# A change to a kernel

A Trainium2 kernel in Tile. Each change is traced through the code before it is run; then its result is given, and at the end why.

## The inputs

From the reference program:

~~~python
D_MODEL = 1024
BATCH = 1
SEQ = 1024
DEPTH = 2
CHUNK = 64
LEFT_CHUNKS = 8
BAND = LEFT_CHUNKS + 1
ATTN_HEAD_DIM = 64
ATTN_HEADS = D_MODEL // ATTN_HEAD_DIM
MAX_REL = 256
DN_HEAD_DIM = 128
DN_HEADS = D_MODEL // DN_HEAD_DIM
DN_WIDTH = DN_HEADS * DN_HEAD_DIM
CONV_K = 4
D_FF = 4 * D_MODEL
EPS = 1e-6
N_MIXERS = 2
N_ATTN_LAYERS = (DEPTH + 1) // 2
N_DN_LAYERS = DEPTH // 2
kernel_name = "hybrid_chunk_attn_gated_deltanet_encoder"
_drawn_inputs = setup_inputs
def setup_inputs(seed: int = 0) -> dict:
    key = jax.random.key(seed)
    ks = jax.random.split(key, 18)
    f32 = jnp.float32
    def nrm(k, shape, fan_in, gain=1.0):
        return jax.random.normal(k, shape, f32) * (gain * fan_in ** -0.5)
    def gains(k, shape):
        return 1.0 + 0.02 * jax.random.normal(k, shape, f32)
    NA, NB = N_ATTN_LAYERS, N_DN_LAYERS
    x = jax.random.normal(ks[0], (BATCH, SEQ, D_MODEL), f32)
    attn_norm = gains(ks[1], (NA, D_MODEL))
    attn_w_qkv = nrm(ks[2], (NA, D_MODEL, 3 * D_MODEL), D_MODEL)
    attn_rel_bias = 0.1 * jax.random.normal(ks[3], (NA, ATTN_HEADS, 2 * MAX_REL + 1), f32)
    attn_w_o = nrm(ks[4], (NA, D_MODEL, D_MODEL), D_MODEL)
    dn_norm = gains(ks[5], (NB, D_MODEL))
    dn_w_in = nrm(ks[6], (NB, D_MODEL, 4 * DN_WIDTH + 2 * DN_HEADS), D_MODEL)
    dn_conv_w = nrm(ks[7], (NB, CONV_K, 3 * DN_WIDTH), CONV_K)
    dn_a_log = jnp.log(jax.random.uniform(ks[8], (NB, DN_HEADS), f32, 1.0, 16.0))
    dt = jnp.exp(jax.random.uniform(ks[9], (NB, DN_HEADS), f32,
                                    math.log(1e-3), math.log(1e-1)))
    dn_dt_bias = dt + jnp.log(-jnp.expm1(-dt))
    dn_head_norm = gains(ks[10], (NB, DN_HEAD_DIM))
    dn_w_o = nrm(ks[11], (NB, DN_WIDTH, D_MODEL), DN_WIDTH)
    mlp_norm = gains(ks[12], (DEPTH, D_MODEL))
    mlp_w_up = nrm(ks[13], (DEPTH, D_MODEL, D_FF), D_MODEL)
    mlp_w_down = nrm(ks[14], (DEPTH, D_FF, D_MODEL), D_FF, gain=0.5)
    final_norm = gains(ks[15], (D_MODEL,))
    return {"x": x, "attn_norm": attn_norm, "attn_w_qkv": attn_w_qkv,
            "attn_rel_bias": attn_rel_bias, "attn_w_o": attn_w_o,
            "dn_norm": dn_norm, "dn_w_in": dn_w_in, "dn_conv_w": dn_conv_w,
            "dn_a_log": dn_a_log, "dn_dt_bias": dn_dt_bias, "dn_head_norm": dn_head_norm,
            "dn_w_o": dn_w_o, "mlp_norm": mlp_norm, "mlp_w_up": mlp_w_up,
            "mlp_w_down": mlp_w_down, "final_norm": final_norm}
def setup_inputs(seed=0):
    import zlib
    import numpy as np
    out = dict(_drawn_inputs(seed))
    spreads = {}
    factors = {'attn_norm': 8.0,
     'attn_rel_bias': 5.131,
     'dn_norm': 3.475,
     'dn_head_norm': 16.223,
     'mlp_norm': 3.303,
     'final_norm': 8.173}
    for name, (base, spread) in spreads.items():
        noise = np.random.default_rng([zlib.crc32(name.encode()), seed]).standard_normal(out[name].shape)
        drawn = base * np.exp(spread * noise) if base else spread * noise
        out[name] = __import__('jax').numpy.asarray(drawn.astype(out[name].dtype))
    for name, factor in factors.items():
        out[name] = (out[name] * factor).astype(out[name].dtype)
    return out
~~~

## The kernel

This version passes the check below. Parts that the changes do not touch are left out, as marked.

~~~python
from contextlib import ExitStack
import concourse.bass as bass
import concourse.tile as tile
from concourse import mybir
from concourse.masks import make_identity
F32 = mybir.dt.float32
F32R = mybir.dt.float32r
I32 = mybir.dt.int32
AF = mybir.ActivationFunctionType
ALU = mybir.AluOpType
AX = mybir.AxisListType
PSUM = bass.MemoryType.PSUM
DRAM = bass.MemoryType.DRAM
P = 128
D = 1024
S = 1024
KT = D // P
HB = 512
BIG = 1.0e30
EPS = 1e-6
# ... lines 21 to 32 left out
RINGS = {"pt": 2, "po": 2, "sp": 1, "pr": 6, "bias": 3, "thi": 4, "tlo": 3, "oh": 1, "ot": 2}
# ... lines 34 to 39 left out
        self.gens, self.slots = list(gens), slots
        self.total, self.done, self.at, self.n = sum(n for _, n in gens), 0, 0, len(gens)
# ... lines 42 to 58 left out
    def tile(self, *args, tag, **more):
        return (self.first if tag in self.tags else self.second).tile(*args, tag=tag, **more)
# ... lines 61 to 65 left out
G = {'u_first':64,'u_second':1,'u_other':0,'u_last':0, 'm_order': 8, 'load': 2.0, 'dload': 2.0, 'dload0': 2.0, 'att0': 3, 'att1': 2, 'att2': 0.5, 'att3': 1, 'att4': 1, 'att5': 0.7, 'att6': 0.6, 'abias': 5, 'aw': 6, 'arl': 4, 'dn_scans': 0, 'dn_decays': 2, 'dn_blocks': 3, 'dn_solves': 0.5, 'dn_inverses': 2, 'dn_prep_values': 4, 'dn_prep_queries': 5, 'dn_loads': 2, 'dn_outs': 7, 'dw': 8, 'drl': 6, 'dgates': 0.5, 'devac': 1, 'dkeys': 4, 'sl_gates': 5.1, 'sl_load': 3.2, 'sl_solve': 9.0, 'sl_inv': 5.0, 'sl_inv2': 3.0, 'sl_u12': 3.0, 'sl_keys': 2.6, 'sl_bias': 3.0, 'sl_kdup': 2.5, 'sl_front': 0.3, 'sl_split': 0.3, 'sl_out': 0.3, 'sl_od': 2.5, 'sl_arl': 1.0, 'sl_drl': 1.0, 'c_pe': 0.3, 'c_other': 0.15, 'c_small': 0.12}
class Clock:
    def __init__(self):
        self.at = {"tensor": 0.0, "vector": 0.0, "scalar": 0.0, "gpsimd": 0.0}
        self.end, self.by, self.table = 0.0, None, None
    @property
    def now(self):
        return self.at["tensor"]
    def load(self, engines):
        return max(self.at[e] for e in engines) - self.now
# ... lines 76 to 102 left out
        if self.by not in (None, engine):
# ... lines 104 to 106 left out
        self.at[engine] = start + self.cost(engine, op, args, more)
        self.end, self.by = max(self.end, self.at[engine] + (G["c_pe"] if engine == "tensor" else G["c_other"])), engine
# ... lines 109 to 112 left out
        self.end, self.by = self.now, None
class Engine:
    def __init__(self, clock, name, real):
        self.clock, self.name, self.real = clock, name, real
    def __getattr__(self, op):
        call = getattr(self.real, op)
        def timed(*args, **more):
            if "dma" not in op:
                self.clock.spend(self.name, op, args, more)
            return call(*args, **more)
# ... lines 123 to 132 left out
        self.priority, self.steps, self.ready = priority, steps, 0.0
        self.engines = ENGINES.get(steps.__name__, ("vector", "scalar"))
class Ring:
    def __init__(self, n, new):
        self.n, self.new, self.held = n, new, []
    def ready(self, now, k=1):
        more = len(self.held) + k - self.n
        return all(t is not None and t <= now for _, t in self.held[:max(more, 0)])
    def take(self):
        if len(self.held) == self.n:
            self.held.pop(0)
        self.held.append([self.new(), None])
        return self.held[-1][0]
    def give(self, tile, t):
        for h in self.held:
            if h[0] is tile:
                h[1] = t
class Trunk:
    def __init__(self, ctx, tc, a, phases=5):
        self.tc, self.nc, self.a = tc, tc.nc, a
        nc = self.nc
        self.const = ctx.enter_context(tc.tile_pool(name="const", bufs=1))
        self.wp = ctx.enter_context(tc.tile_pool(name="wp", bufs=2))
        self.hp = ctx.enter_context(tc.tile_pool(name="hp", bufs=1))
        self.sm = ctx.enter_context(tc.tile_pool(name="sm", bufs=2))
        self.dr = ctx.enter_context(tc.tile_pool(name="dr", bufs=1, space=DRAM))
        self.np = ctx.enter_context(tc.tile_pool(name="np", bufs=1))
        self.acc = ctx.enter_context(tc.tile_pool(name="acc", bufs=2, space=PSUM))
# ... lines 161 to 163 left out
        self.ident = self.const.tile([P, P], F32, name="ident")
        make_identity(nc, self.ident)
        self.ones = self.const.tile([P, 1], F32, name="ones")
        nc.vector.memset(self.ones, 1.0)
        self.norms = self.const.tile([P, 5, KT], F32, name="norms")
        nc.scalar.dma_start(self.norms, a["norms"])
        self.const.tile([P, 16], F32, name="room1", tag="room1")
        self.sm.tile([P, 24], F32, name="room2", tag="room2", bufs=1)
    def nm(self, s):
        self.n += 1
        return f"{s}_{self.n}"
# ... lines 175 to 177 left out
    def load_w(self, src):
        raw = self.wp.tile([P, KT, P], F32, name=self.nm("wraw"), tag="wraw")
        self.wq.dma_start(raw, src)
        hi = self.wp.tile([P, KT, P], F32R, name=self.nm("whi"), tag="whi")
        lo = self.wp.tile([P, KT, P], F32R, name=self.nm("wlo"), tag="wlo")
        self.nc.scalar.activation(hi, raw, AF.Copy)
        self.nc.vector.tensor_tensor(lo, raw, hi.bitcast(F32), ALU.subtract)
        return hi, lo
    def mtile(self, src, rhs, evac):
        for _ in self.mtile_steps(src, rhs, evac):
            pass
    def mtile_steps(self, src, rhs, evac, halves=(0, 1)):
        hi, lo = self.load_w(src)
# ... lines 191 to 197 left out
    def bank(self):
        return self.acc.tile([P, HB], F32, name=self.nm("acc"), tag="acc")
    def nt(self):
        return self.np.tile([P, HB], F32, name=self.nm("nt"), tag="nt", bufs=3)
    def products(self, ps, hi, lo, rhs, h, k0=0, k1=KT):
        nc = self.nc
        for k in range(k0, k1):
            xh, xl = rhs[k][h]
            nc.tensor.matmul(ps, hi[:, k], xh, start=(k == 0), stop=False)
            nc.tensor.matmul(ps, hi[:, k], xl, start=False, stop=False)
            nc.tensor.matmul(ps, lo[:, k], xh, start=False, stop=(k == KT - 1))
    def rsqrt(self, v, n):
        for _ in self.rsqrt_steps(v, n):
            pass
        return self.got
    def rsqrt_steps(self, v, n, who=""):
        nc = self.nc
        sm = self.d1 if who else self.sm
        t = sm.tile([P, n], I32, name=self.nm("rt"), tag="rt" + who, bufs=2)
        y = sm.tile([P, n], F32, name=self.nm("ry"), tag="ry" + who, bufs=4)
        u = sm.tile([P, n], F32, name=self.nm("ru"), tag="ru" + who, bufs=2)
        nc.vector.tensor_single_scalar(t, v.bitcast(I32), 1, ALU.logical_shift_right)
        yield
        nc.vector.tensor_scalar(y.bitcast(I32), t, -1.0, float(0x5F3759DF), ALU.mult, ALU.add)
        yield
        c = 0.375**0.5
        for last in range(2):
            nc.vector.tensor_tensor(u, y, y, ALU.mult)
            yield
            nc.vector.scalar_tensor_tensor(u, u, -0.5 if last else c, v, ALU.mult, ALU.mult)
            yield
            if not last:
                nc.vector.scalar_tensor_tensor(u, u, -1.25 / c, u, ALU.add, ALU.mult)
                yield
            nc.vector.scalar_tensor_tensor(y, u, 1.5 if last else 1.875, y, ALU.add, ALU.mult)
            yield
        self.got = y
    def inv_rms(self, h, s, aux, square=False):
        nc = self.nc
        n = HB // P
        ps = aux()
        for t in range(n):
            nc.tensor.matmul(ps[:, t : t + 1], s[:, t * P : (t + 1) * P], self.ones, start=True, stop=True)
        v = self.sm.tile([P, n], F32, name=self.nm("rv"), tag="rv")
        nc.vector.tensor_scalar(v, ps[:, :n], 1.0 / D, EPS, ALU.mult, ALU.add)
        r = self.rsqrt(v, n)
        if square:
            r2 = self.sm.tile([P, n], F32, name=self.nm("r2"), tag="r2")
            nc.vector.tensor_tensor(r2, r, r, ALU.mult)
            r = r2
        return r
    def inv_rms2(self, sums):
        nc = self.nc
        ps = self.aux()
# ... lines 252 to 254 left out
        v = self.sm.tile([P, 8], F32, name=self.nm("rv"), tag="rv")
# ... lines 256 to 258 left out
    def row_bcast(self, col, dst, aux):
        nc = self.nc
        ps = aux()
        n = col.shape[-1]
        for t in range(n):
            c = col[:, t : t + 1].broadcast_to([P, P])
            nc.tensor.matmul(ps[:, t * P : (t + 1) * P], c, self.ident, start=True, stop=True)
        if dst is not None:
            nc.scalar.activation(dst, ps[:, : n * P], AF.Copy)
        return ps[:, : n * P]
    def square_sum(self, x, k, h, s, tmp):
        nc = self.nc
        c = slice(h * HB, (h + 1) * HB)
        if k == 0:
            nc.scalar.activation(s, x[:, c], AF.Square)
            return
        q = tmp()
        nc.scalar.activation(q, x[:, c], AF.Square)
        nc.vector.tensor_tensor(s, s, q, ALU.add)
    def scale_split(self, x, w, part):
        nc = self.nc
        hi, lo = part
        nc.scalar.activation(hi, x, AF.Copy, scale=w)
        nc.vector.scalar_tensor_tensor(lo, x, w, hi.bitcast(F32), ALU.mult, ALU.subtract)
    def ap_bank(self):
        return self.ap.tile([P, HB], F32, name=self.nm("aux"), tag="aux")
    def sqt(self):
        return self.ap.tile([P, HB], F32, name=self.nm("sqt"), tag="sqt")
    def ssum(self):
        s = self.np.tile([P, S], F32, name=self.nm("ssum"), tag="ssum")
        return s[:, :HB], s[:, HB:]
    def new_R(self):
        return self.np.tile([P, S], F32, name=self.nm("R"), tag="R")
    def prep(self, which):
        rhs, sums = self.hi_lo(), self.ssum()
        first = [True, True]
        def part(x, k, h):
            w = self.norms[:, which, k : k + 1]
            hi, lo = rhs[k][h]
            self.nc.scalar.activation(hi, x, AF.Copy, scale=w)
            more = self.square_add(x, sums[h], first, h, k % 2 == 1)
# ... lines 300 to 303 left out
        def finish():
            R = self.new_R()
            for _ in self.inv_rms2(sums):
                pass
            yield
            for h in range(2):
                self.row_bcast(self.got[:, 4 * h : 4 * h + 4], R[:, h * HB : (h + 1) * HB], self.aux)
            yield R
        return rhs, part, finish()
    def square_add(self, x, s, first, h, vector):
        nc = self.nc
        q = s if first[h] else (self.sqt() if vector else self.nt())[:, : x.shape[-1]]
        nc.scalar.activation(q, x, AF.Square)
# ... lines 317 to 321 left out
    def square_step(self, x, k, s, tmp):
        nc = self.nc
        if k == 0:
            nc.scalar.activation(s, x, AF.Square)
            return
        q = tmp()
        nc.scalar.activation(q, x, AF.Square)
        nc.vector.tensor_tensor(s, s, q, ALU.add)
    def final_norm(self, out):
        nc = self.nc
        sums, R = self.ssum(), []
        first = [True, True]
        def part(x, h, c, pool=False):
            more = self.square_add(x, sums[h][:, c], first, h, not pool)
# ... lines 336 to 338 left out
        def rest(xs, c, order, scaled, room=(), bank=None):
            ps = self.aux()
            n = (c.stop - c.start) // P
            for t in range(n):
                h, u = divmod(c.start + t * P, HB)
                nc.tensor.matmul(ps[:, t : t + 1], sums[h][:, u : u + P], self.ones, start=True, stop=True)
            yield
            v = self.sm.tile([P, n], F32, name=self.nm("rv"), tag="rv" if c.stop < S else "r2")
            nc.vector.tensor_scalar(v, ps[:, :n], 1.0 / D, EPS, ALU.mult, ALU.add)
            yield
            yield from self.rsqrt_steps(v, n)
            if not R:
                R.append(self.new_R())
            r = R[0][:, c]
            rp = self.row_bcast(self.got, r, bank or self.aux)
# ... lines 354 to 356 left out
            for k in order:
                x = xs[k][:, c]
# ... lines 359 to 363 left out
                else:
                    nc.vector.scalar_tensor_tensor(y, x, self.norms[:, 4, k : k + 1], rp, ALU.mult, ALU.mult)
# ... lines 366 to 371 left out
    def prep_up(self, xs, which, pool, xpool, spill):
# ... lines 373 to 375 left out
        sums = self.ssum()
        t1, t2, t3, t4 = [], [], [], []
        diffs = {"t1": t1, "t2": t2, "t3": t3, "t4": t4}
        def squares(k, h):
            self.square_step(xs[k][:, h * HB : (h + 1) * HB], k, sums[h], self.sqt)
        def tile_done(k):
            w = self.norms[:, which, k : k + 1]
            x0, x1 = xs[k][:, :HB], xs[k][:, HB:]
            self.scale_split(x0, w, ops["11" if k < 4 else "21"][k % 4])
            squares(k, 0)
            yield
            if k >= 4:
                self.scale_split(x1, w, ops["22"][k % 4])
            squares(k, 1)
            nc.scalar.dma_start(spill[k], xs[k])
            yield
            if k < 4:
# ... lines 393 to 396 left out
                t1.append(x0)
                yield
                return
            b12, d1 = xs[k - 4][:, HB:], t1[k - 4]
            nc.vector.scalar_tensor_tensor(b12, x1, w, b12, ALU.mult, ALU.subtract)
            t3.append(b12)
            y0, y1 = x0, x1
            if k == KT - 1:
                y0, y1 = (xpool.tile([P, HB], F32, name=self.nm("t"), tag=t) for t in ("r", "q1"))
            nc.vector.scalar_tensor_tensor(y1, x1, w, d1, ALU.mult, ALU.subtract)
            t2.append(y1)
            yield
            nc.vector.scalar_tensor_tensor(y0, x0, w, y1, ALU.mult, ALU.subtract)
            t4.append(y0)
            yield
        def put(t, j, pool):
            hi, lo = ops[t][j]
            self.high(hi, diffs[t][j])
            self.low(lo, diffs[t][j], hi, pool)
        def finish():
            hp = self.hi_lo()
            for t, (b, h) in {"t2": (0, 0), "t1": (4, 0), "t3": (0, 1), "t4": (4, 1)}.items():
                ops[t] = [hp[b + j][h] for j in range(4)]
            put("t2", 0, False)
            put("t2", 1, False)
            yield
            put("t2", 2, False)
            yield
            put("t2", 3, False)
            yield
            r = self.inv_rms2(sums)
            next(r)
            for j in range(4):
                put("t1", j, False)
                for _ in range(3):
                    next(r, None)
            for _ in r:
                pass
            yield
            for j in range(4):
                put("t3", j, False)
            yield
            R = self.new_R()
            for h in range(2):
                self.row_bcast(self.got[:, 4 * h : 4 * h + 4], R[:, h * HB : (h + 1) * HB], (self.aux, self.sqt)[h])
            yield R
            for j in range(4):
                put("t4", j, False)
            yield
        return ops, tile_done, finish()
    def hi_lo(self):
        return [[self.part(self.hp, f"{k}{h}") for h in range(2)] for k in range(KT)]
    def part(self, pool, tag):
        t = pool.tile([P, S], F32R, name=self.nm("xs"), tag=f"x{tag}")
        return t[:, :HB], t[:, HB:]
    def attention(self):
        nc, tc, a = self.nc, self.tc, self.a
        self.od = self.dr.tile([KT, P, S], F32, name="od")
        with ExitStack() as es:
            rhs, R = self.hi_lo(), self.new_R()
# ... lines 457 to 474 stand in the diff
                "acc": Ring(2, self.bank), "nt": Ring(3, self.nt), "pt": Ring(RINGS["pt"], ring("pt")),
                "po": Ring(RINGS["po"], ring("po")), "sp": Ring(RINGS["sp"], ring("sp", 2 * HB)),
                "pr": Ring(RINGS["pr"], ring("pr", 640, pb)), "bias": Ring(RINGS["bias"], ring("bias", 640, pb)),
# ... lines 478 to 498 stand in the diff
            late = [(c, p, (1,)) for n, c in enumerate("kqv") if n >= LATE.get(p, 3)]
# ... lines 500 to 507 stand in the diff
        raw, panel = {}, {}
        def fetch(n):
            if n < len(jobs):
                c, p, halves = jobs[n]
                raw[n] = self.wp.tile([P, KT, P], F32, name=self.nm("wraw"), tag="wraw")
                src = self.a["w_oa"][p] if c == "o" else self.a["w_qkv"][KT * "qkv".index(c) + p]
                nc.sync.dma_start(raw[n], src)
        def weights(n):
            hi = self.wp.tile([P, KT, P], F32R, name=self.nm("whi"), tag="whi")
            lo = self.wp.tile([P, KT, P], F32R, name=self.nm("wlo"), tag="wlo")
            panel[n] = hi, lo
            for s in (slice(0, 4), slice(4, 8)):
                self.high(hi[:, s], raw[n][:, s])
                yield
                self.low(lo[:, s], raw[n][:, s], hi[:, s], True)
                yield
            fetch(n + 2)
# ... lines 525 to 533 stand in the diff
        self.add(G["att2"], self.attn_values())
        self.queue = []
        for h in range(2):
# ... lines 537 to 560 stand in the diff
                self.mark("dense")
        self.finish_tasks()
        return self.orhs
    def out_ahead(self, m, hi, lo, needs):
        ps = self.dense_bank()
        for k in range(KT):
            while any(self.done.get(x, 1e9) > self.clock.now for x in needs[k]):
                self.idle()
            xh, xl = self.orhs[k][0]
            for n, (w, x) in enumerate(((hi, xh), (hi, xl), (lo, xh))):
                self.nc.tensor.matmul(ps, w[:, k], x, start=(k == n == 0), stop=(k == KT - 1 and n == 2))
                self.turn()
        self.started[m] = ps, (hi, lo)
    def place(self, c, p, hd=0):
        key = c, p, hd
        if key not in self.heads:
            pool = self.pp[p % 2]
            if c == "V":
                self.heads[key] = pool.tile([P, S // P, 2, P], F32R, name=self.nm("V"), tag="V", bufs=1)
# ... lines 580 to 591 stand in the diff
        halves = [(hd, slice(hd * 64, hd * 64 + 64), slice(64 - hd * 64, 128 - hd * 64)) for hd in range(2)]
        if c == "q":
            for hd, own, oth in halves:
                nc.scalar.activation(self.place("q", p, hd)[own, s], t[own], AF.Copy, scale=-0.125)
            yield
            for hd, own, oth in halves:
                q = self.place("q", p, hd)
                nc.vector.scalar_tensor_tensor(q[oth, s], t[own], -0.125, q[own, s].bitcast(F32), ALU.mult, ALU.subtract)
            self.give("nt", t)
            yield
        elif c == "k":
            for hd, own, oth in halves:
                self.high(self.place("khi", p, hd)[own, s], t[own])
            yield
            for hd, own, oth in halves:
                hi, lo = self.place("khi", p, hd), self.place("klo", p, hd)
                self.low(lo[own, s], t[own], hi[own, s], True)
                nc.sync.dma_start(hi[oth, s].bitcast(F32), hi[own, s].bitcast(F32))
                yield
                nc.sync.dma_start(lo[oth, s].bitcast(F32), lo[own, s].bitcast(F32))
            self.give("nt", t)
            yield from self.sleep(G["sl_kdup"])
        else:
            V = self.place("V", p)
            tp = yield from self.take("pt")
            pt = tp.rearrange("p (t h d) -> p t h d", t=4, h=2)
            for n in range(4):
                nc.tensor.transpose(pt[:, n].rearrange("p h d -> p (h d)"), t[:, n * P : (n + 1) * P], self.ident)
            self.give("nt", t)
            yield
            hi, lo = V[:, 4 * h : 4 * h + 4, :, 0:64], V[:, 4 * h : 4 * h + 4, :, 64:128]
            self.high(hi, pt)
            yield
            self.low(lo, pt, hi)
            self.give("pt", tp)
            yield
        self.mark(c, p, h)
    def attn_groups(self):
        for p in range(KT):
            if p in LATE:
# ... lines 632 to 634 left out
    def attn_biases(self):
        nc = self.nc
        for head in range(2 * KT):
            b = yield from self.take("bias")
            nc.sync.dma_start(b, self.a["rel"][head])
            yield from self.sleep(G["sl_bias"])
            nc.scalar.activation(b, b, AF.Copy, scale=-1.0)
# ... lines 642 to 645 left out
            self.mark("bias", head)
            yield
    def attn_fronts(self):
        nc = self.nc
        tiles = [(n, *g, i) for n, g in enumerate(self.attn_groups()) for i in range(2)]
        last = {(p, hd): (n, i) for n, p, hd, t0, i in tiles}
        self.probs = {}
        for n, p, hd, t0, i in tiles:
# ... lines 654 to 656 left out
            pr = yield from self.take("pr")
            sp2 = yield from self.take("sp")
# ... lines 659 to 662 left out
            sp = sp2.rearrange("p (c w) -> p c w", c=2)
            q, khi, klo = (self.place(c, p, hd) for c in ("q", "khi", "klo"))
            qs = q[:, t * P : (t + 1) * P]
            for c in range(size // w):
                ks = slice(k0 * P + c * w, k0 * P + (c + 1) * w)
                nc.tensor.matmul(sp[:, c, :w], qs, khi[:, ks], start=True, stop=False)
                nc.tensor.matmul(sp[:, c, :w], qs, klo[:, ks], start=False, stop=True)
            self.add(G["att4"], self.attn_front(n, p, hd, i, size, w, sp2, sp, pr, k0, last[p, hd] == (n, i)))
            yield
    def attn_front(self, n, p, hd, i, size, w, sp2, sp, pr, k0, last):
        nc = self.nc
        yield from self.sleep(G["sl_front"])
        m = self.sm.tile([P, 1], F32, name=self.nm("mx"), tag="mx", bufs=5)
# ... lines 676 to 678 left out
        nc.vector.tensor_tensor_reduce(
            cut(pr[:, :size]), sp[:, : size // w, :w], cut(b[:, 640 - size :]), 1.0, 3.0e38, ALU.add, ALU.min, m)
        self.give("sp", sp2)
        if last:
            self.give("bias", b)
            if hd:
                self.mark("fronts", p)
        yield
        sm = self.sm.tile([P, 1], F32, name=self.nm("sx"), tag="sx", bufs=5)
        nc.scalar.activation(pr[:, :size], pr[:, :size], AF.Exp, bias=m, scale=-1.0, accum_out=sm)
        yield
        rs = self.sm.tile([P, 1], F32, name=self.nm("rs"), tag="rs", bufs=5)
        nc.vector.reciprocal(rs, sm)
        yield
        nc.gpsimd.tensor_scalar(pr[:, :size], pr[:, :size], rs, 1.0, ALU.mult, ALU.mult)
        self.probs.setdefault(n, []).append((pr, k0))
        self.mark("front", n, i)
    def attn_backs(self):
        nc = self.nc
        for n, (p, hd, t0) in enumerate(self.attn_groups()):
# ... lines 699 to 703 left out
            for ci, ch in enumerate(chunks):
                blocks = [(kt, [i for i in range(2) if max(0, t0 + i - 4) <= kt <= t0 + i]) for kt in ch]
                blocks.sort(key=lambda z: -len(z[1]))
                pt = yield from self.take("pt")
                c, use = 0, []
                for kt, qs in blocks:
                    use.append((kt, qs, c))
                    for i in qs:
                        pr, k0 = probs[i]
                        nc.tensor.transpose(pt[:, c : c + P], pr[:, (kt - k0) * P : (kt - k0 + 1) * P], self.ident)
                        c += P
                last = ci == len(chunks) - 1
                if last:
                    self.give("pr", *(pr for pr, _ in probs))
                self.add(G["att5"], self.attn_split(n, p, hd, t0, ci, last, use, pt, c))
                yield
    def attn_split(self, n, p, hd, t0, ci, last, use, pt, c):
        yield from self.sleep(G["sl_split"])
        thi = yield from self.take("thi")
        tlo = yield from self.take("tlo")
        self.high(thi[:, :c], pt[:, :c])
        yield
        self.low(tlo[:, :c], pt[:, :c], thi[:, :c])
        self.give("pt", pt)
        yield
        self.heads["chunk", n, ci] = use, thi, tlo, last
        self.mark("chunk", n, ci)
    def attn_values(self):
        nc = self.nc
        for n, (p, hd, t0) in enumerate(self.attn_groups()):
# ... lines 734 to 736 left out
            while not last:
                yield from self.until("chunk", n, ci)
                use, thi, tlo, last = self.heads.pop(("chunk", n, ci))
                V = self.place("V", p)
                if ci == 0:
                    po = yield from self.take("po")
                for bi, (kt, qs, c0) in enumerate(use):
                    w = len(qs) * P
                    dst = po[:, qs[0] * P : qs[0] * P + w]
                    nc.tensor.matmul(dst, V[:, kt, hd], thi[:, c0 : c0 + w], start=ci == bi == 0, stop=False,
# ... lines 747 to 749 left out
                self.give("thi", thi)
                self.give("tlo", tlo)
                if last and hd == 1 and t0 == 6:
                    self.mark("backs", p)
                if last:
                    self.add(G["att6"], self.attn_out(p, hd, t0, po))
                ci += 1
                yield
    def attn_out(self, p, hd, t0, po):
        nc = self.nc
        own, oth = slice(hd * 64, hd * 64 + 64), slice(64 - hd * 64, 128 - hd * 64)
        yield from self.sleep(G["sl_out"])
        part = yield from self.take("oh")
        nc.scalar.activation(part[own], po[oth, :256], AF.Copy)
        yield
        ot = yield from self.take("ot")
# ... lines 766 to 847 left out
        for _ in last:
# ... lines 849 to 851 left out
        (hi, lo), n = l, len(r)
# ... lines 853 to 855 left out
    def low(self, lo, src, hi, pool=False):
        if pool:
            self.nc.gpsimd.tensor_tensor(lo, src, hi.bitcast(F32), ALU.subtract)
        else:
            self.nc.vector.tensor_tensor(lo, src, hi.bitcast(F32), ALU.subtract)
    def high(self, hi, src):
        self.nc.scalar.activation(hi, src, AF.Copy)
# ... lines 863 to 871 left out
        raw = []
        for j in range(2):
            t = self.wp.tile([P, KT, P], F32, name=self.nm("wraw"), tag="wraw")
# ... lines 875 to 909 left out
    def combine(self, n, g, mp, gt, first):
# ... lines 911 to 914 left out
        def high(z):
            self.high(t[z][:, :HB].bitcast(F32R), t[z][:, HB:])
        def low(z):
            nc.vector.tensor_tensor(t[z][:, HB:].bitcast(F32R), t[z][:, HB:], t[z][:, :HB], ALU.subtract)
            nc.sync.dma_start(gt[n, SUMS.index(z)], t[z])
# ... lines 920 to 947 left out
        raw = [ex.tile([P, KT, P], F32, name=self.nm("wraw"), tag=f"x{2 + n}") for n in range(2)]
# ... lines 949 to 977 left out
        for _ in range(4):
# ... lines 979 to 983 left out
        for _ in range(2):
            next(more)
        yield
    def up(self, i, ops, ap, mp, pp, gr, gt, finish, A, second, first, tail):
        nc = self.nc
        R, room, wait, last = None, [], [], 4 * KT // 2 - 1
        sums, rest, g_of = iter(()), iter(()), {}
# ... lines 991 to 1005 left out
        for n in range(last + 1):
# ... lines 1007 to 1028 left out
            def add(k, ps):
                nc.vector.tensor_tensor(keep[k], ps, keep[k], ALU.add)
            self.block_product(Y, A["11"], ops["11"], True, False)
            beside(0, lambda: next(rest, None), lambda: copied("p1", Y))
            if n == 0:
# ... lines 1034 to 1046 left out
                R = next(finish)
# ... lines 1048 to 1083 left out
            if n < last - 1:
                sums = self.combine(n, dict(g_of), mp, gt, first)
# ... lines 1086 to 1090 left out
        raw = self.wp.tile([P, 4, 2, P], F32, name=self.nm("wraw"), tag="wraw")
        self.wq.dma_start(raw, self.a["w_down"][i, b, u])
        yield
        hi, lo = (self.wp.tile([P, 4, 2, P], F32R, name=self.nm("w" + z), tag="w" + z) for z in ("hi", "lo"))
# ... lines 1095 to 1193 left out
        s = self.np.tile([P, S], F32, name=self.nm("ssum"), tag="ssum")
        hi = [mp.tile([P, HB], F32, name=self.nm("r"), tag=t) for t in ("r", "q1")]
# ... lines 1196 to 1219 left out
        hi, lo = part
# ... lines 1221 to 1242 left out
    def down(self, i, hx, mq, xs, late, gr, gt, ops, first, after, ahead, norm):
        nc = self.nc
        units = [(b, u) for b in range(8) for u in range(4)]
        def add(x, y):
            nc.vector.tensor_tensor(x, y, x, ALU.add)
        A, rest, nxt, more = first
        work, part = None, None
        ready, doing, at = [], [], [0]
        def step():
            at[0] += 1
            early = not part and (G["m_order"] >> (at[0] - 1) % 14) & 1
# ... lines 1254 to 1315 left out
        for _ in ahead:
            pass
    def down_end(self, i, hx, mq, xs, B, A, W, part, norm):
# ... lines 1319 to 1321 left out
        weights = {0: "b", 1: "b", 3: "bb", 4: "b", 5: "bc", 6: "bc", 7: "bd", 8: "cc", 9: "cd", 10: "cd", 11: "cdd",
                   12: "cd", 13: "d", 14: "d", 15: "d"}
        what = {"1": ("y", "11", "11", True, False, 0, 0), "x": ("x", "12", "21", True, True, 0, 0),
# ... lines 1325 to 1327 left out
        banks, ready, fresh, pending = {}, [], [], []
# ... lines 1329 to 1335 left out
        norms = [norm(xs, slice(0, HB), ORD0, half), norm(xs, slice(HB, HB + HB // 2), ORD1, odd, room[:4], self.sqt),
                 norm(xs, slice(HB + HB // 2, S), ORD1, odd, room[4:])]
        for n, (c, p, t) in enumerate(order):
# ... lines 1339 to 1347 left out
            for what_next in BESIDE.get(n, "sa"):
# ... lines 1349 to 1362 left out
                elif what_next == "s":
# ... lines 1364 to 1368 left out
                    ready, fresh = [], []
                else:
                    x = xs[2 * u + m][:, h * HB + t.start : h * HB + t.stop]
                    self.nc.vector.tensor_tensor(x, ps, x, ALU.add)
                    if p in "x453":
                        ready = [(x, h, t, 20 <= n < 24)]
                    if n >= 18:
# ... lines 1376 to 1378 left out
                        ready = []
        for what_next in TAIL:
            (next(pending[0]) if what_next == "s" else next(norms[int(what_next)]))
    def block(self, i, rhs, x, w, which, after, done=None, ahead=iter(()), norm=None):
# ... lines 1383 to 1386 left out
        with tc.tile_pool(name=f"xa{i}", bufs=1) as xa, tc.tile_pool(name=f"xb{i}", bufs=1) as xb, \
                tc.tile_pool(name=f"hx{i}", bufs=1) as hx, tc.tile_pool(name=f"ex{i}", bufs=1) as ex, \
                tc.tile_pool(name=f"mb{i}", bufs=1, space=PSUM) as self.ap, \
                tc.tile_pool(name=f"yz{i}", bufs=2, space=PSUM) as yz:
            self.aux = self.ap_bank
            xp = Pools(xa, [f"x{n}" for n in range(6)], xb)
            xs = self.load_x(xp, x)
# ... lines 1394 to 1399 left out
            got = {}
            def tail():
                rows = self.first_rows(xp, gr, gt, B[0])
                got["A"] = {}
                weights = self.down_weights(i, 0, 0, hx, got["A"], start=True)
# ... lines 1405 to 1433 left out
    def deltanet(self, rhs, finish):
        tc = self.tc
        with ExitStack() as es:
            self.tpp = es.enter_context(tc.tile_pool(name="tp", bufs=2, space=PSUM))
            self.sc = es.enter_context(tc.tile_pool(name="sc", bufs=2, space=PSUM))
            self.dq = es.enter_context(tc.tile_pool(name="dq", bufs=1))
            self.d1 = es.enter_context(tc.tile_pool(name="d1", bufs=1))
            self.db = es.enter_context(tc.tile_pool(name="db", bufs=2))
            self.drhs, self.finish = rhs, finish
            self.aux = lambda: self.tpp.tile([P, HB], F32, name=self.nm("tp"), tag="tp")
            rings = {
# ... lines 1445 to 1447 left out
            for t, n in (("xp", 2), ("cy", 2), ("cz", 2)):
                rings[t] = Ring(n, lambda t=t, n=n: self.db.tile([P, 64 + HB], F32, name=self.nm(t), tag=t, bufs=n))
# ... lines 1450 to 1453 left out
        self.rings, self.heads, self.done, self.tasks = rings, {}, {}, []
        self.clock, self.idled = Clock(), 0.0
        self.orhs, self.started = [[None, None] for _ in range(KT)], {}
    def timed(self, run):
        real = self.nc
        self.nc = Metered(self.clock, real)
        with self.tc.manual_schedule(engines=ENG):
            rhs = run()
        self.nc = real
        return rhs
    def finish_tasks(self):
        for _ in range(10000):
# ... lines 1466 to 1469 left out
    def add(self, priority, steps):
        self.tasks.append(Task(priority, steps))
        self.tasks.sort(key=lambda t: t.priority)
    def turn(self):
        c = self.clock
        for t in list(self.tasks):
            limit = (G["dload"] if ("values", 0) in self.done else G["dload0"]) if self.rings.get("s1") else G["load"]
            if t.ready <= c.now and (t.priority < 1 or c.load(t.engines) < limit):
                c.step()
                if next(t.steps, self) is self:
                    self.tasks.remove(t)
                t.ready = c.end
        c.step()
    def idle(self):
        now = self.clock.now
        self.turn()
        if self.clock.now == now:
            self.clock.at["tensor"] += 0.1
            self.idled += 0.1
    def mark(self, *key):
        self.done[key] = self.clock.end
    def until(self, *key):
        while self.done.get(key, 1e9) > self.clock.now:
            yield
    def sleep(self, t):
        t += self.clock.now
        while self.clock.now < t:
            yield
    def take(self, ring, n=1):
        r = self.rings[ring]
        while not r.ready(self.clock.now, n):
            yield
        return r.take() if n == 1 else [r.take() for _ in range(n)]
    def give(self, ring, *tiles, after=0.0):
        for t in tiles:
            self.rings[ring].give(t, self.clock.end + after)
    def dn_ahead(self):
# ... lines 1507 to 1512 left out
        raw, panel = {}, {}
# ... lines 1514 to 1516 left out
                raw[n] = self.wp.tile([P, KT, P], F32, name=self.nm("wraw"), tag="wraw")
                self.nc.sync.dma_start(
                    raw[n], self.a["w_od"][h] if c == "o" else self.a["w_in"][8 * "qkvz".index(c) + h])
        def weights(n):
            hi = self.wp.tile([P, KT, P], F32R, name=self.nm("whi"), tag="whi")
            lo = self.wp.tile([P, KT, P], F32R, name=self.nm("wlo"), tag="wlo")
            panel[n] = hi, lo
            for s in (slice(0, 4), slice(4, 8)):
                self.high(hi[:, s], raw[n][:, s])
                yield
                self.low(lo[:, s], raw[n][:, s], hi[:, s], True)
                yield
                yield
        def first():
            nc = self.nc
            ab = self.wp.tile([P, KT, P], F32, name=self.nm("wraw"), tag="wraw")
# ... lines 1533 to 1538 left out
            self.wab = w = self.wp.tile([P, KT, P], F32R, name=self.nm("whi"), tag="whi")
# ... lines 1540 to 1546 left out
        self.panel, self.weights, self.fetch = panel, weights, fetch
        return first()
    def dn_run(self):
        nc = self.nc
        self.og = self.dr.tile([8, P, S], F32, name="og")
        jobs, panel, weights = self.jobs, self.panel, self.weights
# ... lines 1553 to 1594 left out
    def dense_bank(self):
        ring = self.rings["acc"]
        while not ring.ready(self.clock.now):
            self.idle()
        return ring.take()
# ... lines 1600 to 1646 left out
        x, y, z, z2, pz, be = t64("gx"), t64("gy"), t64("gz"), t64("gz2"), t64("gp"), t64("be")
        nc.vector.tensor_scalar(x, av, gk[:, 1:2], None, ALU.add)
        nc.vector.scalar_tensor_tensor(y, x, -1.0, x, ALU.mult, ALU.max)
        nc.scalar.activation(be, bv, AF.Exp, scale=-1.0)
# ... lines 1651 to 1696 left out
        ps = tp[:, :256].rearrange("p (n h q) -> p n h q", n=4, h=8)
# ... lines 1698 to 1708 left out
        for h, ps in enumerate(self.abp):
# ... lines 1710 to 1714 left out
        for ps, t in zip(self.abp, self.abt):
# ... lines 1716 to 1720 left out
        for h, (ps, t) in enumerate(zip(self.abp, self.abt)):
# ... lines 1722 to 1839 left out
        ps = yield from self.take("tp")
# ... lines 1841 to 1849 left out
        for k, _ in enumerate(self.rsqrt_steps(v, n, who)):
# ... lines 1851 to 1881 left out
    def dn_solves(self):
        nc, db = self.nc, self.db
        for g in range(2):
# ... lines 1885 to 1918 left out
            tmp = self.np.tile([P, S], F32, name=self.nm("ft"), tag="ssum")
# ... lines 1920 to 1969 left out
        ps = tp[:, :256].rearrange("p (q t) -> p q t", t=32)
# ... lines 1971 to 1983 left out
        ps = tp[:, :256].rearrange("p (q t) -> p q t", t=32)
# ... lines 1985 to 2001 left out
        ps = tp.rearrange("p (q t) -> p q t", t=64)
# ... lines 2003 to 2010 left out
        ps = tp.rearrange("p (q t) -> p q t", t=64)
# ... lines 2012 to 2019 left out
        ps = tp.rearrange("p (q t) -> p q t", t=P)
# ... lines 2021 to 2141 left out
    def dn_scans(self, odd):
        nc, db = self.nc, self.db
        for h in range(odd, 8, 2):
# ... lines 2145 to 2150 left out
            for p in range(8):
                vn = u[:, p]
                ps = yield from self.take("s1")
                if st is not None:
                    nc.tensor.matmul(ps[:, 0], WQ[:, p, 0], st, start=True, stop=True, skip_group_check=True)
                    ready = self.clock.end
# ... lines 2157 to 2165 left out
                ready = self.clock.end
# ... lines 2167 to 2177 left out
                ready = self.clock.end
# ... lines 2179 to 2244 left out
    def dn_reload(self):
        todo = [(q, k) for q in range(2) for k in range(7)]
        ts = {}
        for n in range(len(todo) + 2):
            if n < len(todo):
                q, k = todo[n]
                yield from self.until("out", k)
                ring = ("xp", "cy", "cz")[n % 3]
                ts[n] = ring, (yield from self.take(ring))
                self.nc.sync.dma_start(ts[n][1][:, :HB], self.og[k, :, q * HB : (q + 1) * HB])
            if n >= 2:
# ... lines 2256 to 2263 left out
                ring, t = ts.pop(n - 2)
# ... lines 2265 to 2269 left out
    def run(self, out, phases=5):
# ... lines 2271 to 2273 left out
        got = []
# ... lines 2275 to 2292 left out
    def load_x(self, pool, src, which=range(KT)):
        xs = []
# ... lines 2295 to 2325 left out
def kernel(**inputs):
# ... lines 2327 to 2331 left out
    for name, arr in layout(inputs).items():
        arrays[f"in_{name}_dram"] = arr
        args[name] = nc.dram_tensor(
# ... lines 2335 to 2340 left out
~~~

## The check

Each version is built for the chip and then run in the instruction-level simulator with its race detector on. The run must end, and the outputs must be finite and agree with the reference within bounds. A version can fail by a data race, a semaphore race, a deadlock, NaN or inf, wrong values, a read of memory that it has not written, or a refusal by the build. The simulator fills memory that was never written with NaN and refuses most reads of bytes that still belong to an earlier tile. Tile gives a tile its slot at its first write; tiles of one tag take their slots in the order in which the code first writes them, while other ready work may be reordered; a deadlock over slots is found when the kernel is built.

## Change 1, to the kernel above

~~~diff
--- before.py
+++ after.py
@@ -457,18 +457,17 @@
             self.pp = [es.enter_context(tc.tile_pool(name=f"pp{n}", bufs=2)) for n in range(2)]
             pb = self.pb = es.enter_context(tc.tile_pool(name="pb", bufs=2))
             self.pss = es.enter_context(tc.tile_pool(name="pss", bufs=1, space=PSUM))
-            early = [self.load_w(a["w_qkv"][2 * KT])]
+            raws = [self.wp.tile([P, KT, P], F32, name=self.nm("wraw"), tag="wraw") for _ in range(2)]
             xs = [self.pp[1].tile([P, S], F32, name=self.nm("x"), tag=t) for t in ("q", "khi", "klo") * 2]
             x2 = self.pp[1].tile([P, 2, S], F32, name=self.nm("x"), tag="V", bufs=1)
             xs += [x2[:, 0], x2[:, 1]]
-            for h in range(2):
-                for k in range(KT):
-                    c = slice(h * HB, (h + 1) * HB)
-                    nc.sync.dma_start(xs[k][:, c], a["x"][k, :, c])
-                if h == 0:
-                    early.append(self.load_w(a["w_qkv"][0]))
-            def tmp():
-                return pb.tile([P, HB], F32, name=self.nm("xt"), tag="thi", bufs=RINGS["thi"])
+            for what in ("v0", 0, "v1", 1, 2, "q0", 3, "q1", 4, 5, 6, 7) + tuple(range(KT, 2 * KT)):
+                if isinstance(what, str):
+                    n = slice(4 * int(what[1]), 4 * int(what[1]) + 4)
+                    nc.sync.dma_start(raws["vq".index(what[0])][:, n], a["w_qkv"][2 * KT * (what[0] == "v")][:, n])
+                else:
+                    c = slice(what // KT * HB, (what // KT + 1) * HB)
+                    nc.sync.dma_start(xs[what % KT][:, c], a["x"][what % KT, :, c])
             def ring(tag, width=HB, pool=self.pss, dtype=F32):
                 return lambda: pool.tile([P, width], dtype, name=self.nm(tag), tag=tag, bufs=RINGS[tag])
             self.begin({
@@ -478,21 +477,65 @@
                 "thi": Ring(RINGS["thi"], ring("thi", HB, pb, F32R)),
                 "tlo": Ring(RINGS["tlo"], ring("tlo", HB, pb, F32R)),
                 "oh": Ring(RINGS["oh"], ring("oh", 256, pb)), "ot": Ring(RINGS["ot"], ring("ot", 256, pb))})
-            sums = self.ssum()
-            banks = [[self.rings[r].take() for _ in range(2)] for r in ("acc", "pt")]
-            for h in range(2):
-                for k in range(KT):
-                    self.scale_split(xs[k][:, h * HB : (h + 1) * HB], self.norms[:, 0, k : k + 1], rhs[k][h])
-                s = sums[h]
-                for k in range(KT):
-                    self.square_sum(xs[k], k, h, s, tmp)
-                for w, ps in zip(early, banks):
-                    self.products(ps[h], *w, rhs, h)
-                aux = self.rings["po"].new
-                r = self.inv_rms(h, s, aux)
-                self.row_bcast(r, R[:, h * HB : (h + 1) * HB], aux)
-            self.R, self.arhs = R, rhs
-            return self.timed(lambda: self.attn_run(banks))
+            self.R, self.arhs, self.asums = R, rhs, self.ssum()
+            return self.timed(lambda: self.attn_run(raws, xs))
+    def attn_start(self, raws, xs, banks):
+        nc = self.nc
+        warm = self.rings["po"].new()
+        for _ in range(16):
+            nc.tensor.matmul(warm[:, :P], self.ident, self.ident, start=True, stop=True)
+        ws = [[self.wp.tile([P, KT, P], F32R, name=self.nm(t), tag=t) for t in ("whi", "wlo")] for _ in range(2)]
+        for what in ("v0", 0, "v1", 1, 2, "q0", 3, "q1", 4, 5, 6, 7):
+            if isinstance(what, str):
+                n = slice(4 * int(what[1]), 4 * int(what[1]) + 4)
+                w = "vq".index(what[0])
+                (hi, lo), raw = ws[w], raws[w]
+                self.high(hi[:, n], raw[:, n])
+                self.low(lo[:, n], raw[:, n], hi[:, n])
+            else:
+                self.scale_split(xs[what][:, :HB], self.norms[:, 0, what : what + 1], self.arhs[what][0])
+        def three(w, k, h):
+            self.products(banks[w][h], *ws[w], self.arhs, h, k, k + 1)
+        for w, k in ((0, 0), (0, 1), (0, 2), (1, 0), (0, 3), (1, 1), (0, 4), (1, 2), (0, 5), (1, 3), (0, 6), (1, 4),
+                     (0, 7), (1, 5), (1, 6), (1, 7)):
+            three(w, k, 0)
+        return three
+    def attn_x(self, xs):
+        for k in range(KT):
+            self.scale_split(xs[k][:, HB:], self.norms[:, 0, k : k + 1], self.arhs[k][1])
+            self.mark("x", k)
+            yield
+    def attn_norms(self, xs):
+        nc = self.nc
+        for h in range(2):
+            s, c = self.asums[h], slice(h * HB, (h + 1) * HB)
+            for k in range(KT):
+                if h:
+                    yield from self.until("x", k)
+                x = xs[k][:, c]
+                nc.scalar.activation(x if k else s, x, AF.Square)
+                if k:
+                    nc.vector.tensor_tensor(s, s, x, ALU.add)
+                yield
+            ps = yield from self.take("po")
+            for t in range(4):
+                nc.tensor.matmul(ps[:, t : t + 1], s[:, t * P : (t + 1) * P], self.ones, start=True, stop=True)
+            yield
+            v = self.sm.tile([P, 4], F32, name=self.nm("rv"), tag="rv")
+            nc.vector.tensor_scalar(v, ps[:, :4], 1.0 / D, EPS, ALU.mult, ALU.add)
+            self.give("po", ps)
+            yield from self.rsqrt_steps(v, 4)
+            r = self.got
+            yield from self.sleep(0.5)
+            ps = yield from self.take("po")
+            for t in range(4):
+                nc.tensor.matmul(
+                    ps[:, t * P : (t + 1) * P], r[:, t : t + 1].broadcast_to([P, P]), self.ident, start=True, stop=True)
+            yield
+            nc.scalar.activation(self.R[:, c], ps, AF.Copy)
+            self.give("po", ps)
+            self.mark("R", h)
+            yield
     def attn_jobs(self):
         jobs = []
         for p in range(KT):
@@ -500,8 +543,10 @@
             soon = [(c, p + 1, (0,) if n >= LATE.get(p + 1, 3) else (0, 1)) for n, c in enumerate("kqv") if p + 1 < KT]
             jobs.append(late + soon)
         return jobs
-    def attn_run(self, banks):
-        nc = self.nc
+    def attn_run(self, raws, xs):
+        nc = self.nc
+        banks = [[self.rings[r].take() for _ in range(2)] for r in ("acc", "pt")]
+        three = self.attn_start(raws, xs, banks)
         jobs = [j for l in [[("k", 0, (0, 1))]] + self.attn_jobs() for j in l]
         full = max(n for n, (c, p, halves) in enumerate(jobs) if 0 in halves)
         jobs += [("o", m, (0,)) for m in range(2)]
@@ -525,9 +570,17 @@
             self.mark("panel", n)
         fetch(0)
         fetch(1)
-        for _ in weights(0):
-            pass
         self.clock.reset()
+        self.add(0.1, self.attn_x(xs))
+        self.add(0.2, self.attn_norms(xs))
+        self.add(0.3, weights(0))
+        for k in range(KT):
+            while self.done.get(("x", k), 1e9) > self.clock.now:
+                self.idle()
+            for w in range(2):
+                three(w, k, 1)
+                for _ in range(3):
+                    self.turn()
         self.add(G["abias"], self.attn_biases())
         self.add(G["att0"], self.attn_fronts())
         self.add(G["att1"], self.attn_backs())
@@ -537,24 +590,28 @@
             for c, r, ps in zip("vq", ("acc", "pt"), banks):
                 self.add(G["att3"], self.attn_evac(c, 0, h, ps[h], r))
         for n, (c, p, halves) in enumerate(jobs):
-            while n and ("panel", n) not in self.done:
+            while ("panel", n) not in self.done:
                 self.idle()
             hi, lo = panel.pop(n)
             if n + 1 < len(jobs):
                 self.add(G["aw"], weights(n + 1))
+            if n == 0:
+                while not self.rings["sp"].ready(self.clock.now):
+                    self.idle()
+                both = self.rings["sp"].take()
             if c == "o":
                 needs = [[("reload", 0, k)] for k in range(KT - 1)]
                 needs.append([("out", KT - 1, hd, t) for hd in range(2) for t in (0, 2)])
                 self.out_ahead(p, hi, lo, needs)
                 continue
             for h in halves:
-                ps = self.dense_bank()
+                ps = self.dense_bank() if n else both[:, h * HB : (h + 1) * HB]
                 for k in range(KT):
                     xh, xl = self.arhs[k][h]
                     for m, (w, x) in enumerate(((hi, xh), (hi, xl), (lo, xh))):
                         nc.tensor.matmul(ps, w[:, k], x, start=(k == m == 0), stop=(k == KT - 1 and m == 2))
                         self.turn()
-                self.add(G["att3"], self.attn_evac(c, p, h, ps, "acc"))
+                self.add(G["att3"], self.attn_evac(c, p, h, ps, "acc" if n else "sp" if h else None, None if n else both))
             if n == full:
                 self.add(G["arl"], self.attn_reload())
             if n == len(jobs) - 3:
@@ -580,12 +637,14 @@
             else:
                 self.heads[key] = pool.tile([P, S], F32R, name=self.nm(c), tag=c)
         return self.heads[key]
-    def attn_evac(self, c, p, h, ps, ring):
+    def attn_evac(self, c, p, h, ps, ring, tile=None):
         nc = self.nc
         s = slice(h * HB, (h + 1) * HB)
+        yield from self.until("R", h)
         t = yield from self.take("nt")
         nc.vector.tensor_tensor(t, ps, self.R[:, s], ALU.mult)
-        self.give(ring, ps)
+        if ring:
+            self.give(ring, ps if tile is None else tile)
         yield
         if p >= 2:
             yield from self.until("backs" if c == "v" else "fronts", p - 2)
~~~

### Trace

1. Hunks in order.
 - attention(): `load_w` calls become two `wraw` tiles (`raws`); x and weight DMAs are interleaved on sync; `tmp` is removed.
 - The inline norm and products code is removed. `asums` is stored and `raws, xs` are passed on.
 - New `attn_start` (a warm `po` tile, two `whi`/`wlo` pairs `ws`, half-0 splits and products), `attn_x` (half-1 splits), and `attn_norms` (in-place squares, `po` tiles, R).
 - attn_run: banks are taken there, `weights(0)` becomes a task, and the half-1 products are interleaved with `turn`.
 - Job 0 uses the two-bank `sp` tile `both`.
 - attn_evac: waits for ("R", h) and has an optional ring and tile.

2. DMA pieces. `w_qkv[2 * KT * (what[0] == "v")]` gives index 16 for v and 0 for q, the old indices. "v0" fills k 0..3 and "v1" fills 4..7, and likewise for q. `xs[what % KT][:, c]` covers 0..7 in half 0 and 8..15 in half 1. Every byte of raws and xs is written once. The `wraw` first writes come in the order v, q, which is allocation order. Closed.

3. `wraw` slots. `wp` has `bufs=2`. `fetch(0)` and `fetch(1)` take the third and fourth tiles. The readers of raws[0] and raws[1] are the `high` and `low` calls of `attn_start`, all emitted before the fetches, so those DMAs wait only on earlier instructions. Closed.

4. Half-0 products. Trip (0,0) follows the "v0" split and x 0; (0,4) follows "v1" in the emitted list; the last trip is (1,7). `products(..., k, k+1)` starts at k 0 and stops at k 7 in each of two `acc` and two `pt` banks of 512 fp32, one group per bank. The Trainium skill's PSUM page says a start flag clears bits over a whole bank; here no two groups share one. The warm matmuls read `ident`, which `make_identity` wrote, and land in a `po` tile that nothing reads. Closed.

5. In-place squares. `nc.scalar.activation(x if k else s, x, AF.Square)` overwrites xs. Half 0 was already read by `scale_split` in `attn_start`; half 1 waits for `("x", k)`, marked after its split. Does anything else read the squared x? The printed job code reads only `arhs`. For k 0 the square goes to s, so s is written before the first add. Closed.

6. R and evacuation. `attn_norms` marks ("R", h) after the copy into R. `attn_evac` yields `until("R", h)` before reading `self.R[:, s]`. For job 0, half 0 passes ring None and half 1 passes "sp" with `both`, so `both` is given back once, after the second read. The two halves are 2 KiB each, a bank apiece. Closed.

7. `whi` slots. Which tiles of tag `whi` exist, and when does each end? `ws` creates number 1 (v) and number 2 (q), and `wp` gives the tag 2 slots with no override. `weights(0)` creates number 3, which needs the slot of number 1. A slot is free only after all accessors of its tile. The accessors of number 1 include `three(0, k, 1)` for k = 0..7:
 `self.products(banks[w][h], *ws[w], self.arhs, h, k, k + 1)`.
 In the old code `for _ in weights(0): pass` came after every product that read the early panels. That order is gone.

8. When does `weights(0)` emit its first write? It is added as `self.add(0.3, weights(0))`, after attn_x at 0.1 and attn_norms at 0.2, and before the k loop. The first trip is k = 0: ("x", 0) is not in `done`, so `self.idle()` calls `turn`. Each Task starts with `ready` 0.0, and the test `t.ready <= c.now and (t.priority < 1 or ...)` holds for all three, since their priorities are below 1 and no load limit applies. So the first turn emits, in order:
 - attn_x k=0: scalar Copy to arhs[0][1] hi, vector low;
 - attn_norms k=0: scalar Square;
 - weights(0): scalar `self.high(hi[:, 0:4], raw[0][:, 0:4])` into `whi` number 3.
 No `three(w, k, 1)` has been emitted yet, and attn_x for k = 1..7 has not either.

9. Could `weights(0)` hold back by itself? Its body starts with the tile calls and goes straight to `self.high(...)`; it contains no `until` and no `take`. The `wp` pool is not one of the `Ring` objects, so `take` does not guard it. Nothing closes the suspicion here.

10. Follow it. The scalar write of `whi` number 3 waits for the last read of number 1, `three(0, 7, 1)` on TensorE. That matmul reads `self.arhs[7][1]`, whose hi half is written by attn_x trip k=7 through `nc.scalar.activation(hi, x, AF.Copy, scale=w)`. That activation is emitted on scalar after the `high` of weights(0). The Trainium skill's PSUM page says the ScalarE queue is strict FIFO, so if that queue keeps the written order, the activation cannot pass the blocked `high`. Cycle: scalar `high` → TensorE `three(0,7,1)` → scalar attn_x k=7 → scalar `high`. A middle trip shows the same: `three(0,1,1)` already needs scalar attn_x k=1, behind the blocked `high`.

11. Could the scheduler move attn_x ahead of the `high`? The code runs under `self.tc.manual_schedule(engines=ENG)`, with emission order steered by a clock; the value of ENG is in lines left out. If scalar keeps the written order, the cycle is certain. If scalar were free to reorder ready work, the `high` could wait while attn_x goes first, and no cycle would form. The careful clock, rings and `until` waits make sense only if the emitted order is the queue order.

12. Remaining places. Job 0's `sp` take waits with `idle` until the ring is ready. `weights(1)`, added after job 0's panel is popped, takes the slot of number 2, all of whose readers have been emitted by then; that reuse is sound. Tag "rv" in `sm` gets two tiles in sequence over its two slots. For the xs slots in pp[1], the p = 1 heads come after the R marks of early jobs, so no cycle shows there.

13. Weighing. The DMA pieces, PSUM groups, squares and R waits close. The one fault is the third `whi` tile, first written in turn one while the first tile still has eight trips of reads to be emitted, on an in-order engine that also feeds those reads. It precedes any value check, and the slot cycle would be found at build. The forecast is a deadlock, with the unseen ENG as the remaining doubt.

Verdict before the run: it deadlocks (chance of passing: 10 in 100).

### Result

The version deadlocked.

~~~text
DeadlockException: Deadlock detected!
Tile wraw_41_281 (needed by I-282, InstDMACopy from kernel.py::559) is waiting for a slot of tag 'wraw' of pool 'wp' (bufs=2); all of that tag's slots are held by wraw_37_246, wraw_38_248.
Tile whi_39_253 (needed by I-255, InstActivation from kernel.py::122) is waiting for a slot of tag 'whi' of pool 'wp' (bufs=2); all of that tag's slots are held by whi_33_170, whi_35_172.
Tile bias_150_814 (needed by I-815, InstDMACopy from kernel.py::698) is waiting for a slot of tag 'bias' of pool 'pb' (bufs=3); all of that tag's slots are held by bias_48_352, bias_53_396, bias_68_492.
If the tiles on a line above must be live at the same time, raise bufs= for their tag or give some of them another tag.
  line 2396, in kernel: with tile.TileContext(nc) as tc, ExitStack() as ctx:
~~~

## Trying a fix

Steps 7 to 10 found it: whi_39, first written by I-255 in weights(0), waits while whi_33 and whi_35, the pairs of `ws`, hold both slots. wraw_41 is its `fetch(2)`, behind wraw_37 and wraw_38. `weights(0)` must be added after the half-1 products are emitted.

~~~diff
--- before.py
+++ after.py
@@ -574,5 +574,4 @@
         self.add(0.1, self.attn_x(xs))
         self.add(0.2, self.attn_norms(xs))
-        self.add(0.3, weights(0))
         for k in range(KT):
             while self.done.get(("x", k), 1e9) > self.clock.now:
@@ -582,4 +581,5 @@
                 for _ in range(3):
                     self.turn()
+        self.add(0.3, weights(0))
         self.add(G["abias"], self.attn_biases())
         self.add(G["att0"], self.attn_fronts())
~~~

All sixteen `three(w, k, 1)` calls and all eight attn_x steps now precede the first write of the third `whi` and `wlo`, so both slots can come free. Job 0 still waits for its panel, and no tile is added. The bias line is likely only a follower of the blocked scalar queue. The changed emission times could expose a second order fault, such as p = 1 heads reusing xs slots before the half-1 squares, but the extra wait makes that less likely. Chance of passing: 85 in 100.

The patched version passed the check.

The run confirms that the deadlock is gone and no second fault appears; the patched version was not run on a chip. The patch cures the fault and gives up the written overlap of `weights(0)` with the half-1 products. With two `whi` slots little of that overlap was to be had, since the third `whi` tile cannot be written before `three(0, 7, 1)` has read the first. The cause's "must be added after the half-1 products" is too strong: room outside the two `whi` slots for one early pair would also break the circle. The forecast's bias remark remains unproven.

## Why change 1 failed

A tile's first write waits until a slot of its tag is released, which takes every use of the tile that holds it, those emitted later included. This comes from the pool's slot count and the message. If the waiting engine also feeds those uses with work that stands behind the waiting write, and its written order is kept, as `manual_schedule` keeps it for the engines it lists, the wait never ends. The old inline drain of `weights(0)` came after every early product, which protected these lines.

On a chip. The build stops while the instructions are being ordered, so no program exists and nothing reaches a chip.

The trace in hindsight. Steps 7, 8 and 10 decided it, and they hold. Step 11 left open whether the scalar order is fixed under `manual_schedule(engines=ENG)`, with ENG's value unprinted; the deadlock supports a fixed order, and so does the patched version, which passes after only the place of one `add` changed. Step 12's remark that p = 1 heads come after "the R marks of early jobs" rests on `until("R", h)`, which is a wait per half. The `wraw` and bias lines of the message were not foreseen. The `wraw` line follows from `fetch(2)` at the end of `weights(0)`, and the bias line likely follows from the same stall.

To carry over. When a helper that was drained inline becomes a scheduled task, count the tiles of each tag still to be read by code emitted later. If the task's first write needs one of those slots, check whether anything that the remaining readers need stands behind that write, on the same in-order queue or by way of other engines.
